# A change to a kernel

A Trainium2 kernel in Tile for eight cores. Each change is traced through the code before it is run; then its result is given, and at the end why.

## The inputs

From the reference program:

~~~python
D_MODEL = 1024
BATCH = 1
SEQ = 256
DEPTH = 1
D_RNN = 1024
RG_BLOCKS = 4
RG_BW = D_RNN // RG_BLOCKS
CONV_W = 4
RG_C = 8.0
N_HEADS = 16
N_KV = 4
HEAD_DIM = 64
HPG = N_HEADS // N_KV
CMP_LEN = 32
CMP_STRIDE = 16
CMP_HID = 256
SEL_LEN = 64
SEL_TOPN = 16
WINDOW = 512
Q_BLK = 64
D_FF = -(-8 * D_MODEL // (3 * 256)) * 256
EPS = 1e-6
FORCE_SCORE = 1e6
Q_W = N_HEADS * HEAD_DIM
KV_W = N_KV * HEAD_DIM
IN_SPLITS = (D_RNN, D_RNN, Q_W, KV_W, KV_W, KV_W, KV_W, KV_W, KV_W, 3 * N_HEADS, 2 * D_MODEL)
D_IN = sum(IN_SPLITS)
kernel_name = "hawk_nsa_parallel_gated_hybrid"
_drawn_inputs = setup_float32
def setup_float32(seed: int = 0) -> dict:
    key = jax.random.key(0)
    ks = jax.random.split(key, 32)
    f32 = jnp.float32
    L = DEPTH
    def nrm(k, shape, fan_in):
        return jax.random.normal(k, shape, f32) * (fan_in ** -0.5)
    a0 = jax.random.uniform(ks[8], (L, D_RNN), f32, 0.9, 0.999)
    return {
        "x": jax.random.normal(ks[0], (BATCH, SEQ, D_MODEL), f32),
        "norm1": 1.0 + 0.02 * jax.random.normal(ks[1], (L, D_MODEL), f32),
        "w_in": nrm(ks[2], (L, D_MODEL, D_IN), D_MODEL),
        "conv_w": nrm(ks[3], (L, CONV_W, D_RNN), CONV_W),
        "conv_b": 0.01 * jax.random.normal(ks[4], (L, D_RNN), f32),
        "rg_wa": nrm(ks[5], (L, RG_BLOCKS, RG_BW, RG_BW), RG_BW),
        "rg_ba": 0.01 * jax.random.normal(ks[6], (L, D_RNN), f32),
        "rg_wi": nrm(ks[7], (L, RG_BLOCKS, RG_BW, RG_BW), RG_BW),
        "rg_bi": 0.01 * jax.random.normal(ks[9], (L, D_RNN), f32),
        "rg_lambda": jnp.log(a0) - jnp.log1p(-a0),
        "q_norm": 1.0 + 0.02 * jax.random.normal(ks[10], (L, HEAD_DIM), f32),
        "k_norm": 1.0 + 0.02 * jax.random.normal(ks[11], (L, 3, HEAD_DIM), f32),
        "cmp_pos_k": 0.02 * jax.random.normal(ks[12], (L, CMP_LEN, HEAD_DIM), f32),
        "cmp_pos_v": 0.02 * jax.random.normal(ks[13], (L, CMP_LEN, HEAD_DIM), f32),
        "cmp_k_w1": nrm(ks[14], (L, CMP_LEN * HEAD_DIM, CMP_HID), CMP_LEN * HEAD_DIM),
        "cmp_k_w2": nrm(ks[15], (L, CMP_HID, HEAD_DIM), CMP_HID),
        "cmp_v_w1": nrm(ks[16], (L, CMP_LEN * HEAD_DIM, CMP_HID), CMP_LEN * HEAD_DIM),
        "cmp_v_w2": nrm(ks[17], (L, CMP_HID, HEAD_DIM), CMP_HID),
        "w_rg_out": nrm(ks[18], (L, D_RNN, D_MODEL), D_RNN),
        "w_nsa_out": nrm(ks[19], (L, Q_W, D_MODEL), Q_W),
        "w_o": nrm(ks[20], (L, D_MODEL, D_MODEL), D_MODEL),
        "norm2": 1.0 + 0.02 * jax.random.normal(ks[21], (L, D_MODEL), f32),
        "w_gate": nrm(ks[22], (L, D_MODEL, D_FF), D_MODEL),
        "w_up": nrm(ks[23], (L, D_MODEL, D_FF), D_MODEL),
        "w_down": nrm(ks[24], (L, D_FF, D_MODEL), D_FF),
    }
def setup_float32(seed=0):
    import zlib
    import numpy as np
    out = dict(_drawn_inputs(seed))
    spreads = {}
    factors = {'norm1': 6.776,
     'conv_b': 7.174,
     'rg_ba': 38.505,
     'rg_bi': 34.521,
     'q_norm': 8.0,
     'k_norm': 8.0,
     'cmp_pos_k': 41.208,
     'cmp_pos_v': 64.0,
     'norm2': 13.037}
    for name, (base, spread) in spreads.items():
        noise = np.random.default_rng([zlib.crc32(name.encode()), seed]).standard_normal(out[name].shape)
        drawn = base * np.exp(spread * noise) if base else spread * noise
        out[name] = __import__('jax').numpy.asarray(drawn.astype(out[name].dtype))
    for name, factor in factors.items():
        out[name] = (out[name] * factor).astype(out[name].dtype)
    return out
def setup_inputs():
    return {k: jnp.asarray(v).astype(jnp.bfloat16) for k, v in setup_float32(0).items()}
~~~

## The kernel

This version passes the check below. Parts that the changes do not touch are left out, as marked.

~~~python
import contextlib
import concourse.bass as bass
from concourse import mybir
from concourse.masks import make_identity
F32 = mybir.dt.float32
BF = mybir.dt.bfloat16
ALU = mybir.AluOpType
ACTF = mybir.ActivationFunctionType
AX = mybir.AxisListType
C8 = ("core_a", "core_b", "hbm")
C4 = ("core_a", "core_b")
GROUPS = [list(range(8))]
def input_shard_spec():
    return {
        "conv_w": (None, None, C4),
        "conv_b": (None, C4),
        "rg_wa": (None, C4, None, "hbm"),
        "rg_wi": (None, C4, None, "hbm"),
        "rg_ba": (None, C8),
        "rg_bi": (None, C8),
        "rg_lambda": (None, C8),
        "w_rg_out": (None, C8, None),
# ... lines 23 to 29 left out
def kernel(tc, ins, outs):
    nc = tc.nc
    V, S, G, T, SP = nc.vector, nc.scalar, nc.gpsimd, nc.tensor, nc.sync
# ... lines 33 to 43 left out
    ):
        def ps(shape, dt=F32, name="p", tag="a"):
            pool = {"a": pool_a, "s": pool_s, "r": pool_r, "c": pool_c}[tag]
            return pool.tile(shape, dt, name=name, tag=tag)
        order = contextlib.ExitStack()
        order.enter_context(tc.manual_schedule())
        xin = act.tile([128, 2, 1024], BF, name="xin")
        prow1 = cst.tile([8, 128], BF, name="prow1")
        prowA = cst.tile([12, 128], BF, name="prowA")
        prowB = cst.tile([36, 128], BF, name="prowB")
        g2c = cst.tile([128, 1], BF, name="g2c")
        lamc = cst.tile([128, 1], BF, name="lamc")
        SP.dma_start(out=xin[:, 0], in_=x[0, 0:128])
        S.dma_start(out=xin[:, 1], in_=x[0, 128:256])
        S.dma_start(out=prow1[:], in_=ins["norm1"][0].rearrange("(k p) -> k p", p=128))
        S.dma_start(out=lamc[:], in_=ins["rg_lambda"][0].rearrange("(p o) -> p o", o=1))
        sp_pid = SP.snap(SP.partition_id())
        sp_grp = SP.snap(sp_pid // 2)
        ident = cst.tile([128, 128], BF, name="ident")
        make_identity(nc, ident[:])
        one1 = cst.tile([128, 2], F32, name="one1")
        V.memset(one1[:], 1.0)
        V.memset(prowB[:], 0.0)
        ones = cst.tile([128, 128], BF, name="ones")
        V.memset(ones[:], 1.0)
        wz = cst.tile([128, 512], BF, name="wz")
        V.memset(wz[:], 0.0)
        def preload(func, after, name):
            d = cst.tile([128, 1], F32, name=name)
            S.activation(out=d[:], in_=after, func=func, scale=0.0, bias=1.0)
        def warm(n, tag="r"):
            p = ps([128, 512], name="pwarm", tag=tag)
            for _ in range(n):
                T.matmul(p[:], lhsT=ones[:], rhs=wz[:], start=True, stop=True)
        preload(ACTF.Softplus, one1[:, 0:1], "dm0")
        for dst, src in ((prowA[0:8, :], ins["conv_w"][0].rearrange("w (h p) -> (w h) p", p=128)),
# ... lines 80 to 82 left out
                         (prowB[1:2, :], ins["k_norm"][0, 1:3].rearrange("(o a) d -> o (a d)", o=1)),
                         (prowB[2:3, 0:64], ins["k_norm"][:, 0])):
            G.dma_start(out=dst, in_=src)
        wi = w_in.rearrange("(k p) n -> p k n", p=128)
        w_q = wts.tile([128, 8, 128], BF, name="w_q")
        w_nat = wts.tile([128, 8, 304], BF, name="w_nat")
        w_rx = wts.tile([128, 8, 256], BF, name="w_rx")
        w_ry = wts.tile([128, 8, 128], BF, name="w_ry")
        w_kv = wts.tile([128, 8, 2, 64], BF, name="w_kv")
        w_mg = wts.tile([128, 8, 2, 128], BF, name="w_mg")
        KV0 = 3072
        w_c1 = wts.tile([128, 2, 16, 256], BF, name="w_c1")
        w_c2 = wts.tile([128, 2, 2, 64], BF, name="w_c2")
        w_a = wts.tile([128, 2, 2, 128], BF, name="w_a")
        w_ro = wts.tile([128, 1024], BF, name="w_ro")
        w_no = wts.tile([128, 1024], BF, name="w_no")
# ... lines 99 to 123 left out
        xcol = act.tile([128, 2, 128], BF, name="xcol")
        SP.dma_start(out=xcol[:], in_=x[0, :, bass.ds(sp_pid * 128, 128)].rearrange("(i p) n -> p i n", p=128))
        w_o = wts.tile([128, 8, 128], BF, name="w_o")
        SP.dma_start(out=w_o[:], in_=ins["w_o"][0].rearrange("(k p) n -> p k n", p=128))
        w_g = wts.tile([128, 8, 352], BF, name="w_g")
        w_u = wts.tile([128, 8, 352], BF, name="w_u")
        w_d = wts.tile([128, 2, 1024], BF, name="w_d")
        w_d2 = wts.tile([96, 1024], BF, name="w_d2")
        SP.dma_start(out=w_g[:, 0:4], in_=ins["w_gate"][0, 0:512].rearrange("(k p) n -> p k n", p=128))
        mhalf = cst.tile([128, 8], F32, name="mhalf")
        V.memset(mhalf[:], -0.5)
        qz = act.tile([128, 4, 256], BF, name="qz")
        V.memset(qz[:], 0.0)
        perm = cst.tile([128, 128], BF, name="perm")
        V.tensor_copy(perm[:, 0:64], ident[:, 64:128])
        V.tensor_copy(perm[:, 64:128], ident[:, 0:64])
        bones = cst.tile([128, 2], BF, name="bones")
# ... lines 141 to 143 left out
        mask = cst.tile([128, 128], BF, name="mask")
# ... lines 145 to 147 left out
        zx = act.tile([128, 2, 260], BF, name="zx")
        V.memset(zx[:, :, 0:3], 0.0)
        cb = ps([128, 512], name="cb", tag="c")
        warm(4)
        par1 = cst.tile([128, 8], F32, name="par1")
        ssx = act.tile([128, 2], F32, name="ssx")
        sq = tmp.tile([128, 1024], BF, name="sq")
        S.activation(out=sq[:], in_=xin[:, 0, :], func=ACTF.Square, accum_out=ssx[:, 0:1])
        pTs = [ps([128, 2, 256], BF, name="pT", tag=t) for t in "sssr"]
        def x_trans(i):
            for k in range(8):
                T.transpose(pTs[k // 2][:, k % 2, i * 128:(i + 1) * 128], xin[:, i, k * 128:(k + 1) * 128], ident[:])
        def pT(k):
            return pTs[k // 2][:, k % 2, :]
# ... lines 162 to 165 left out
        sq = tmp.tile([128, 1024], BF, name="sq")
        V.tensor_tensor_reduce(out=sq[:], in0=xin[:, 1, :], in1=xin[:, 1, :], scale=1.0, scalar=0.0,
                               op0=ALU.mult, op1=ALU.add, accum_out=ssx[:, 1:2])
        V.tensor_copy(par1[:], pps1[:])
        V.tensor_scalar(out=ssx[:], in0=ssx[:], scalar1=1.0 / 1024, scalar2=1e-6, op0=ALU.mult, op1=ALU.add)
        rsx = act.tile([128, 2], F32, name="rsx")
        G.tensor_tensor(out=rsx[:], in0=ssx[:], in1=mhalf[:, 0:2], op=ALU.pow)
        eqk = act.tile([128, 2], F32, name="eqk")
        V.tensor_scalar(out=eqk[:], in0=ssx[:], scalar1=1e-6, scalar2=None, op0=ALU.mult)
        hT = act.tile([128, 8, 256], BF, name="hT")
        def projT(w, name, tag="a", p=None, ks=range(8)):
            if p is None:
                p = ps([128, 256], name=name, tag=tag)
            for k in ks:
                T.matmul(p if isinstance(p, bass.AP) else p[:], lhsT=w(k), rhs=hT[:, k, :], start=(k == 0), stop=(k == 7))
            return p
        sp = cst.tile([128, 1], F32, name="sp")
        S.activation(out=sp[:], in_=lamc[:], func=ACTF.Softplus, scale=-1.0)
        pq = ps([128, 256], name="pq")
        for a in range(4):
            S.activation(out=hT[:, a, :], in_=pT(a), func=ACTF.Copy, scale=par1[:, a:a + 1])
            V.tensor_scalar(out=hT[:, a + 4, :], in0=pT(a + 4), scalar1=par1[:, a + 4:a + 5], scalar2=None, op0=ALU.mult)
            for k in (a, a + 4):
                T.matmul(pq[:], lhsT=w_q[:, k, :], rhs=hT[:, k, :], start=(k == 0), stop=(k == 7))
        sp4 = cst.tile([128, 2], F32, name="sp4")
        hrs = act.tile([128, 2], F32, name="hrs")
        dg = act.tile([128, 2, 2, 128], BF, name="dg")
        Rb = act.tile([128, 256], F32, name="Rb")
        parA = cst.tile([128, 12], F32, name="parA")
        parB = cst.tile([128, 36], F32, name="parB")
        gk = cst.tile([128, 2], F32, name="gk")
        hb = cst.tile([128, 2], F32, name="hb")
        cdiag = cst.tile([128, 8, 128], BF, name="cdiag")
        ident2 = cst.tile([128, 128], BF, name="ident2")
        g2h = cst.tile([128, 1], F32, name="g2h")
        cmask = cst.tile([128, 2, 15], BF, name="cmask")
        cval = cst.tile([128, 2], F32, name="cval")
        gtv = act.tile([128, 2, 2], F32, name="gtv")
        posb = cst.tile([128, 32], BF, name="posb")
        kcT = act.tile([128, 15], BF, name="kcT")
        vc = act.tile([128, 64], BF, name="vc")
        pcT = act.tile([128, 4, 128], BF, name="pcT")
        pcn = act.tile([128, 4, 16], BF, name="pcn")
        G.affine_select(out=mask[:], in_=mask[:], compare_op=ALU.is_ge, fill=-1e30, base=0,
                        pattern=[[-1, 128]], channel_multiplier=1)
        pA, pB, pR = cb[:, 208:220], cb[:, 220:256], cb[:, 256:512]
        def params_a():
            T.matmul(pA, lhsT=prowA[:], rhs=ident[0:12, 0:12], start=True, stop=True)
            V.tensor_copy(parA[:], pA)
            V.tensor_scalar(out=sp4[:, 0:1], in0=sp[:], scalar1=4.0, scalar2=None, op0=ALU.mult)
            V.tensor_scalar(out=sp4[:, 1:2], in0=sp[:], scalar1=-4.0, scalar2=None, op0=ALU.mult)
            V.tensor_scalar(out=hb[:], in0=parA[:, 10:12], scalar1=0.5, scalar2=None, op0=ALU.mult)
        def params_b():
            T.matmul(pB, lhsT=prowB[:], rhs=ident[0:36, 0:36], start=True, stop=True)
        def params_b2():
            S.copy(parB[:], pB)
            S.copy(posb[:], pB[:, 4:36])
        def params_gk(m):
            if m == 0:
                G.tensor_scalar(out=gk[:, 0:1], in0=parB[:, 0:1], scalar1=parB[:, 1:2], scalar2=0.125, op0=ALU.mult, op1=ALU.mult)
            else:
                G.tensor_scalar(out=gk[:, 1:2], in0=parB[:, 0:1], scalar1=parB[:, 2:3], scalar2=0.125, op0=ALU.mult, op1=ALU.mult)
        def params_2():
            V.tensor_scalar(out=g2h[:], in0=g2c[:], scalar1=0.5, scalar2=None, op0=ALU.mult)
        def diag_r():
            for i in range(2):
                V.tensor_scalar(out=dg[:, 0, i, :], in0=ident[:], scalar1=rsx[:, i:i + 1], scalar2=None, op0=ALU.mult)
            for i in range(2):
                V.scalar_tensor_tensor(out=dg[:, 1, i, :], in0=ident[:], scalar=rsx[:, i:i + 1], in1=dg[:, 0, i, :],
                                       op0=ALU.mult, op1=ALU.subtract)
        def bcast_r():
            for l in range(2):
                T.matmul(pR, lhsT=ones[:], rhs=dg[:, l].rearrange("p a b -> p (a b)"), start=(l == 0), stop=(l == 1))
            S.copy(Rb[:], pR)
        qsq = act.tile([128, 256], BF, name="qsq")
        def q_ev():
            V.tensor_copy(qz[0:64, 0, :], pq[0:64, :])
            V.tensor_copy(qz[64:128, 3, :], pq[64:128, :])
        rq = act.tile([128, 2, 2], F32, name="rq")
        rq0 = act.tile([128, 4], F32, name="rq0")
        pqss = []
        def q_swap():
            pqs = ps([128, 256], name="pqs", tag="s")
            T.matmul(pqs[:], lhsT=perm[:], rhs=qz[:, 0, :], start=True, stop=False)
            T.matmul(pqs[:], lhsT=perm[:], rhs=qz[:, 3, :], start=False, stop=True)
            pqss.append(pqs)
        def q_rms():
            prq = ps([128, 4], name="prq", tag="s")
            for i in range(2):
                T.matmul(prq[:, 2 * i:2 * i + 2], lhsT=qsq[:, i * 128:(i + 1) * 128], rhs=bones[:], start=True, stop=True)
            for i in range(2):
                V.tensor_scalar(out=rq0[:, 2 * i:2 * i + 2], in0=prq[:, 2 * i:2 * i + 2], scalar1=1.0 / 64,
                                scalar2=eqk[:, i:i + 1], op0=ALU.mult, op1=ALU.add)
        kT = act.tile([128, 256], BF, name="kT")
        vN = act.tile([128, 2, 128], BF, name="vN")
        gth = act.tile([128, 2, 48], F32, name="gth")
        ssk = act.tile([128, 4], F32, name="ssk")
        rk = act.tile([128, 4], F32, name="rk")
        gt = act.tile([128, 2, 3, 2], F32, name="gt")
        pns = []
        def nat(i, ks=range(8)):
            if len(pns) <= i:
                pns.append(ps([128, 304], name="pnat", tag="s"))
            for k in ks:
                T.matmul(pns[i][:], lhsT=hT[:, k, i * 128:(i + 1) * 128], rhs=w_nat[:, k, :], start=(k == 0), stop=(k == 7))
        def nat_ev(i):
            p = pns[i]
            if i == 0:
                kk = tmp.tile([128, 128], F32, name="kk")
                V.tensor_copy(kk[:], p[:, 0:128])
            for a in range(2):
                sk = tmp.tile([128, 64], BF, name="sk")
                if i == 1:
                    S.activation(out=sk[:], in_=p[:, a * 64:(a + 1) * 64], func=ACTF.Square, accum_out=ssk[:, 2 + a:3 + a])
                    continue
                V.tensor_tensor_reduce(out=sk[:], in0=kk[:, a * 64:(a + 1) * 64], in1=kk[:, a * 64:(a + 1) * 64], scale=1.0, scalar=0.0,
                                       op0=ALU.mult, op1=ALU.add, accum_out=ssk[:, 2 * i + a:2 * i + a + 1])
            V.tensor_scalar(out=ssk[:, 2 * i:2 * i + 2], in0=ssk[:, 2 * i:2 * i + 2], scalar1=1.0 / 64,
                            scalar2=eqk[:, i:i + 1], op0=ALU.mult, op1=ALU.add)
        def nat_v(i):
            V.tensor_scalar(out=vN[:, i, :], in0=pns[i][:, 128:256], scalar1=rsx[:, i:i + 1], scalar2=None, op0=ALU.mult)
        def nat_g(i):
            S.activation(out=gth[:, i, :], in_=pns[i][:, 256:304], func=ACTF.Tanh, scale=hrs[:, i:i + 1])
        kns = []
        def k_norm(i):
            kn = tmp.tile([128, 128], BF, name="kn")
            for a in range(2):
                V.tensor_scalar(out=kn[:, a * 64:(a + 1) * 64], in0=pns[i][:, a * 64:(a + 1) * 64],
                                scalar1=rk[:, 2 * i + a:2 * i + a + 1], scalar2=None, op0=ALU.mult)
            kns.append(kn)
        pks = []
        def k_trans(i):
            if not pks:
                pks.append(ps([128, 256], BF, name="pk", tag="r"))
            T.transpose(pks[0][:, i * 128:(i + 1) * 128], kns[i][:], ident[:])
        def k_ev():
            V.tensor_scalar(out=kT[:], in0=pks[0][:], scalar1=gk[:, 0:1], scalar2=None, op0=ALU.mult)
        def gates():
            for i in range(2):
                V.tensor_scalar(out=gt[:, i], in0=gth[:, i, :].rearrange("p (b h) -> p b h", b=3)[:, :, bass.ds(v_pid * 2, 2)],
                                scalar1=0.5, scalar2=0.5, op0=ALU.mult, op1=ALU.add)
            V.tensor_tensor(out=gtv[:], in0=gt[:, :, 0, :], in1=cval[:].unsqueeze(2).to_broadcast([128, 2, 2]), op=ALU.mult)
        sums = act.tile([128, 2, 4], F32, name="sums")
        mx = act.tile([128, 2, 4], F32, name="mx")
        nb = act.tile([128, 2, 4], F32, name="nb")
        P0 = act.tile([128, 4, 128], BF, name="P0")
        P1 = act.tile([128, 4, 256], BF, name="P1")
        rs = act.tile([128, 2, 4], F32, name="rs")
        PT0 = act.tile([128, 4, 128], BF, name="PT0")
        PT1 = act.tile([128, 4, 2, 128], BF, name="PT1")
        sps = []
        def scores0(h):
            if h == 0:
                sps.append(ps([128, 4, 128], name="s0", tag="s"))
            s0 = sps[0]
            for c in (2 * h, 2 * h + 1):
                T.matmul(s0[:, c, :], lhsT=qz[:, c, 0:128], rhs=kT[:, 0:128], start=True, stop=False)
                T.matmul(s0[:, c, :], lhsT=ident[:], rhs=mask[:], start=False, stop=True)
        def scores1(h):
            s = ps([128, 2, 256], name="s1", tag="s")
            sps.append(s)
            for a in range(2):
                T.matmul(s[:, a, :], lhsT=qz[:, 2 * h + a, 128:256], rhs=kT[:], start=True, stop=False)
                T.matmul(s[:, a, 128:256], lhsT=ident[:], rhs=mask[:], start=False, stop=True)
        def smax(i, h, cs=None):
            c0, n = (0, 2) if cs is None else (cs, 1)
            b0 = 2 * h if i == 0 else 0
            V.reduce_max(out=mx[:, i, 2 * h + c0:2 * h + c0 + n], in_=sps[(1 + h) * i][:, b0 + c0:b0 + c0 + n], axis=AX.X)
        def snb(i, h):
            V.tensor_scalar(out=nb[:, i, 2 * h:2 * h + 2], in0=mx[:, i, 2 * h:2 * h + 2], scalar1=rq[:, i, h:h + 1],
                            scalar2=-1.0, op0=ALU.mult, op1=ALU.mult)
        def sexp(i, c):
            h, a = c // 2, c % 2
            src = sps[0][:, c, :] if i == 0 else sps[1 + h][:, a, :]
            dst = P0[:, c, :] if i == 0 else P1[:, c, :]
            S.activation(out=dst, in_=src, func=ACTF.Exp, scale=rq[:, i, h:h + 1], bias=nb[:, i, c:c + 1],
                         accum_out=sums[:, i, c:c + 1])
        def prs(i, h):
            hs_ = (0, 1) if i == 0 else (h,)
            c0, c1 = 2 * hs_[0], 2 * hs_[-1] + 2
            V.reciprocal(rs[:, i, c0:c1], sums[:, i, c0:c1])
        def pscale(i, cs, E):
            P = P0 if i == 0 else P1
            for c in cs:
                E.tensor_scalar(out=P[:, c, :], in0=P[:, c, :], scalar1=rs[:, i, c:c + 1],
                                scalar2=gt[:, i, 1 + c % 2, c // 2:c // 2 + 1], op0=ALU.mult, op1=ALU.mult)
        rsg = act.tile([128, 2], F32, name="rsg")
        def pscale_s(h):
            V.tensor_tensor(out=rsg[:], in0=rs[:, 1, 2 * h:2 * h + 2], in1=gt[:, 1, 1:3, h], op=ALU.mult)
            for a in range(2):
                S.activation(out=P1[:, 2 * h + a, :], in_=P1[:, 2 * h + a, :], func=ACTF.Copy, scale=rsg[:, a:a + 1])
        pts = {}
        def ptrans(i, h):
            if i == 0:
                pt = ps([128, 4, 128], BF, name="pt0", tag="s")
                for c in range(4):
                    T.transpose(pt[:, c, :], P0[:, c, :], ident[:])
            else:
                pt = ps([128, 2, 2, 128], BF, name="pt1", tag="s")
                for a in range(2):
                    for b in range(2):
                        T.transpose(pt[:, a, b, :], P1[:, 2 * h + a, b * 128:(b + 1) * 128], ident[:])
            pts[i, h] = pt
        def ptev(i, h, E):
            dst = PT0[:] if i == 0 else PT1[:, 2 * h:2 * h + 2]
            (E.copy if E is S else E.tensor_copy)(dst, pts[i, h][:])
        xr = act.tile([128, 2, 256], BF, name="xr")
        thg = act.tile([128, 2, 256], F32, name="thg")
        av = act.tile([128, 256], F32, name="av")
        tl = act.tile([128, 256], F32, name="tl")
        a2 = act.tile([128, 256], F32, name="a2")
        m2 = act.tile([128, 256], F32, name="m2")
        u = act.tile([128, 256], F32, name="u")
        hs = act.tile([128, 256], F32, name="hs")
        zy = act.tile([128, 256], F32, name="zy")
        y2 = act.tile([128, 256], F32, name="y2")
        zh = act.tile([128, 256], F32, name="zh")
        ua = act.tile([128, 256], BF, name="ua")
        rxs = []
        def rg_x(hf):
            p = projT(lambda k: w_rx[:, k, hf * 128:(hf + 1) * 128], "prx", tag="ar"[hf])
            rxs.append(p)
        def rg_zx(hf):
            p = rxs[hf]
            V.tensor_tensor(out=zx[:, hf, 3:259], in0=p[:], in1=Rb[:], op=ALU.mult)
        def rg_conv(hf):
            pc = ps([128, 256], name="pc", tag="ra"[hf])
            for j in range(4):
                T.matmul(pc[:], lhsT=cdiag[:, 2 * j + hf, :], rhs=zx[:, hf, j:j + 256], start=(j == 0), stop=(j == 3))
            V.tensor_scalar(out=xr[:, hf, :], in0=pc[:], scalar1=parA[:, 8 + hf:9 + hf], scalar2=None, op0=ALU.add)
        def rg_gate(m):
            p = ps([128, 256], name="pg", tag="r")
            for k in range(2):
                T.matmul(p[:], lhsT=w_a[:, m, k, :], rhs=xr[:, k, :], start=(k == 0), stop=(k == 1))
            S.activation(out=thg[:, m, :], in_=p[:], func=ACTF.Tanh, scale=0.5, bias=hb[:, m:m + 1])
        def rg_a1():
            S.activation(out=av[:], in_=thg[:, 0, :], func=ACTF.Exp, scale=sp4[:, 1:2], bias=sp4[:, 1:2])
            S.activation(out=tl[:], in_=thg[:, 0, :], func=ACTF.Tanh, scale=sp4[:, 0:1], bias=sp4[:, 0:1])
        def rg_a2():
            V.tensor_tensor(out=a2[:], in0=av[:], in1=av[:], op=ALU.mult)
        def rg_a3():
            V.scalar_tensor_tensor(out=m2[:], in0=a2[:], scalar=1.0, in1=tl[:], op0=ALU.add, op1=ALU.mult)
        def rg_ui():
            V.scalar_tensor_tensor(out=u[:], in0=thg[:, 1, :], scalar=1.0,
                                   in1=xr[:, bass.ds(v_half, 1), :].rearrange("p o t -> p (o t)"), op0=ALU.add, op1=ALU.mult)
        def rg_sqrt():
            S.activation(out=m2[:], in_=m2[:], func=ACTF.Sqrt, scale=1.0 / 16)
        def rg_scan():
            G.memset(m2[:, 0:1], 0.25)
            G.tensor_tensor(out=u[:], in0=u[:], in1=m2[:], op=ALU.mult)
        def rg_hs():
            V.tensor_tensor_scan(out=hs[:], data0=av[:], data1=u[:], initial=0.0, op0=ALU.mult, op1=ALU.add)
        SQC = 0.044715 ** 0.5
        GC = 0.7978845608028654
        def rg_y(ks):
            p = projT(lambda k: w_ry[:, k, :], "pry", tag="r", p=rxs[2] if len(rxs) > 2 else None, ks=ks)
            if len(rxs) < 3:
                rxs.append(p)
        def rg_y1():
            V.tensor_tensor(out=zy[:], in0=rxs[2][:], in1=Rb[:], op=ALU.mult)
        def rg_y2():
            S.activation(out=y2[:], in_=zy[:], func=ACTF.Square, scale=SQC)
        def rg_y2b():
            V.scalar_tensor_tensor(out=y2[:], in0=y2[:], scalar=1.0, in1=zy[:], op0=ALU.add, op1=ALU.mult)
        def rg_zh():
            G.tensor_tensor(out=zh[:], in0=zy[:], in1=hs[:], op=ALU.mult)
        def rg_y3():
            S.activation(out=y2[:], in_=y2[:], func=ACTF.Tanh, scale=GC)
        def rg_u():
            V.scalar_tensor_tensor(out=ua[:], in0=y2[:], scalar=1.0, in1=zh[:], op0=ALU.add, op1=ALU.mult)
        def out_proj(w, act_in, dst, dst_r, tags, h, between=lambda: None):
            for q in range(2):
                p = ps([128, 4, 128], name="po", tag=tags[q])
                for n in range(4):
                    T.matmul(p[:, n, :], lhsT=w[:, (4 * q + n) * 128:(4 * q + n + 1) * 128],
                             rhs=act_in[:, h * 128:(h + 1) * 128], start=True, stop=True)
                if q == 0:
                    V.tensor_copy(dst[h][:, 0:4], p[:])
                    between()
                else:
                    S.copy(dst[h][:, 4:8], p[:])
            xchg(dst_r[h], dst[h][:], rearrange="R p S t -> S p R t")
        ya = [act.tile([128, 8, 128], BF, name=f"ya{i}") for i in range(2)]
        ya_r = [act.tile([128, 8, 128], BF, name=f"ya_r{i}") for i in range(2)]
        yb = [act.tile([128, 8, 128], BF, name=f"yb{i}") for i in range(2)]
        yb_r = [act.tile([128, 8, 128], BF, name=f"yb_r{i}") for i in range(2)]
        hps = [cb[:, 0:30].rearrange("p (c n) -> p c n", c=2)]
        pc2 = cb[:, 64:128]
        pkt = cb[0:64, 160:175]
        sc = cb[:, 256:316].rearrange("p (a b c) -> p a b c", a=2, b=2)
        hid2 = act.tile([128, 2, 2, 15], F32, name="hid2")
        hidb = act.tile([128, 2, 2, 15], BF, name="hidb")
        kcs = act.tile([128, 64], BF, name="kcs")
        kch = act.tile([128, 64], F32, name="kch")
        ssc = act.tile([128, 2], F32, name="ssc")
        e4 = act.tile([128, 4, 15], F32, name="e4")
        st4 = act.tile([128, 4], F32, name="st4")
        st5 = act.tile([128, 4], F32, name="st5")
        kv2 = [act.tile([128, 256], BF, name=f"kv2{m}") for m in range(2)]
        cps = []
        def cmp_z():
            cps.append(projT(lambda k: w_kv[:, k].rearrange("p a b -> p (a b)"), "pkc"))
        def cmp_lo(m):
            r = slice(64 * m, 64 * m + 64)
            V.tensor_tensor(out=kv2[m][r, :], in0=cps[0][r, :], in1=Rb[r, :], op=ALU.mult)
        def cmp_sh(m):
            p = ps([128, 256], name="psh")
            a, b = slice(64 * m, 64 * m + 64), slice(64 - 64 * m, 128 - 64 * m)
            T.matmul(p[b, 0:255], lhsT=ident[a, a], rhs=kv2[m][a, 1:256], start=True, stop=True)
            cps.append(p)
        def cmp_hi(m):
            b = slice(64 - 64 * m, 128 - 64 * m)
            (S.copy if m else V.tensor_copy)(kv2[m][b, 0:255], cps[1 + m][b, 0:255])
        def cmp_pos(m, cs=(0, 1)):
            if m == 1:
                hps.append(ps([128, 2, 15], name="hidv", tag="r"))
            for c in cs:
                for j in range(16):
                    T.matmul(hps[m][:, c, :], lhsT=w_c1[:, m, j, c * 128:(c + 1) * 128],
                             rhs=posb[:, 16 * m + j:16 * m + j + 1].to_broadcast([128, 15]), start=(c == 0 and j == 0), stop=False)
        def cmp_hid(m, cs=(0, 1)):
            for c in cs:
                for j in range(16):
                    T.matmul(hps[m][:, c, :], lhsT=w_c1[:, m, j, c * 128:(c + 1) * 128], rhs=kv2[m][:, 2 * j:2 * j + 225:16],
                             start=False, stop=(c == 1 and j == 15))
        def cmp_g1(m):
            S.activation(out=hid2[:, m], in_=hps[m][:] if m else hps[m], func=ACTF.Square, scale=SQC)
        def cmp_g2(m):
            V.scalar_tensor_tensor(out=hid2[:, m], in0=hid2[:, m], scalar=1.0, in1=hps[m][:] if m else hps[m], op0=ALU.add, op1=ALU.mult)
        def cmp_g3(m):
            S.activation(out=hid2[:, m], in_=hid2[:, m], func=ACTF.Tanh, scale=GC)
        def cmp_g4(m):
            V.scalar_tensor_tensor(out=hidb[:, m], in0=hid2[:, m], scalar=1.0, in1=hps[m][:] if m else hps[m], op0=ALU.add, op1=ALU.mult)
        kcn = act.tile([128, 64], BF, name="kcn")
        def cmp_w2(m):
            dst = pc2[0:15, :] if m == 0 else cb[0:15, 400:464]
            for c in range(2):
                T.matmul(dst, lhsT=hidb[:, m, c, :], rhs=w_c2[:, m, c, :], start=(c == 0), stop=(c == 1))
        def cmp_vc():
            S.activation(out=vc[0:15, :], in_=cb[0:15, 400:464], func=ACTF.Copy, scale=0.5)
        def cmp_kn():
            V.tensor_scalar(out=kch[0:15, :], in0=pc2[0:15, :], scalar1=0.5, scalar2=None, op0=ALU.mult)
            V.tensor_tensor_reduce(out=kcs[0:15, :], in0=kch[0:15, :], in1=kch[0:15, :], scale=1.0, scalar=0.0,
                                   op0=ALU.mult, op1=ALU.add, accum_out=ssc[0:15, 0:1])
            V.tensor_scalar(out=ssc[0:15, 0:1], in0=ssc[0:15, 0:1], scalar1=1.0 / 64, scalar2=1e-6, op0=ALU.mult, op1=ALU.add)
            G.tensor_tensor(out=ssc[0:15, 1:2], in0=ssc[0:15, 0:1], in1=mhalf[0:15, 0:1], op=ALU.pow)
        def cmp_kt():
            V.tensor_scalar(out=kcn[0:15, :], in0=kch[0:15, :], scalar1=ssc[0:15, 1:2], scalar2=None, op0=ALU.mult)
            T.matmul(pkt, lhsT=kcn[0:15, :], rhs=ident[0:15, 0:15], start=True, stop=True)
            S.activation(out=kcT[0:64, :], in_=pkt, func=ACTF.Copy, scale=gk[0:64, 1:2])
        def cmp_s():
            for i in range(2):
                for h in range(2):
                    T.matmul(sc[:, i, h, :], lhsT=qz[:, 2 * h, i * 128:(i + 1) * 128], rhs=kcT[:], start=True, stop=False)
                    T.matmul(sc[:, i, h, :], lhsT=ident[:], rhs=cmask[:, i, :], start=False, stop=True)
        def bc15(a):
            return a.unsqueeze(2).to_broadcast([128, 4, 15])
        def cmp_m1():
            V.tensor_tensor(out=e4[:], in0=sc.rearrange("p a b c -> p (a b) c"), in1=bc15(rq[:].rearrange("p a b -> p (a b)")), op=ALU.mult)
        def cmp_m2():
            V.reduce_max(out=st4[:], in_=e4[:], axis=AX.X)
        def cmp_m3():
            V.tensor_tensor(out=e4[:], in0=e4[:], in1=bc15(st4[:]), op=ALU.subtract)
            S.activation(out=e4[:], in_=e4[:], func=ACTF.Exp)
        def cmp_m4():
            V.reduce_sum(out=st5[:], in_=e4[:], axis=AX.X)
        def cmp_m5():
            V.tensor_tensor(out=e4[:], in0=e4[:], in1=bc15(gtv[:].rearrange("p i h -> p (i h)")), op=ALU.mult)
            V.reciprocal(st5[:], st5[:])
        def cmp_m6():
            V.tensor_tensor(out=pcn[:, :, 0:15], in0=e4[:], in1=bc15(st5[:]), op=ALU.mult)
        def cmp_pt():
            pct = ps([16, 4, 128], name="pct", tag="c")
            for c in range(4):
                T.matmul(pct[:, c, :], lhsT=pcn[:, c, :], rhs=ident[:], start=True, stop=True)
            V.tensor_copy(pcT[0:16, 0:2], pct[:, 0:2])
            S.copy(pcT[0:16, 2:4], pct[:, 2:4])
        oT = act.tile([128, 256], BF, name="oT")
        ovs = []
        def pv_main():
            po = ps([128, 2, 128], name="pov")
            ovs.append(po)
            pv_pt(po)
        def pv_c():
            po = ovs[0]
            for i in range(2):
                for h in range(2):
                    T.matmul(po[64 * h:64 * h + 64, i, :], lhsT=vc[:], rhs=pcT[:, 2 * i + h, :], start=False, stop=(i == 1))
            V.tensor_copy(oT[:], po[:].rearrange("p a b -> p (a b)"))
        def pv_pt(po):
            rr = [slice(64 * h, 64 * h + 64) for h in range(2)]
            for h in range(2):
                for a in range(2):
                    T.matmul(po[rr[h], 0, :], lhsT=vN[:, 0, a * 64:(a + 1) * 64], rhs=PT0[:, 2 * h + a, :], start=(a == 0), stop=False)
            for h in range(2):
                for a in range(2):
                    for b in range(2):
                        T.matmul(po[rr[h], 1, :], lhsT=vN[:, b, a * 64:(a + 1) * 64], rhs=PT1[:, 2 * h + a, b, :], start=False, stop=False)
        mgz = act.tile([128, 2, 256], F32, name="mgz")
        mgt = act.tile([128, 2, 256], BF, name="mgt")
        pmgs = []
        def mg(m, ks=range(8)):
            if not pmgs:
                pmgs.append(ps([128, 2, 256], name="pmg"))
            projT(lambda k: w_mg[:, k, m, :], "pmg", p=pmgs[0][:, m], ks=ks)
        def mg_ev(m):
            V.tensor_tensor(out=mgz[:, m, :], in0=pmgs[0][:, m], in1=Rb[:], op=ALU.mult)
            S.activation(out=mgt[:, m, :], in_=mgz[:, m, :], func=ACTF.Tanh, scale=0.5)
        t_r = [act.tile([128, 8, 128], BF, name=f"t_r{i}") for i in range(2)]
        h2r = [act.tile([128, 8, 128], BF, name=f"h2r{i}") for i in range(2)]
        sq_r = act.tile([128, 8, 2], F32, name="sq_r")
        TOK = ((0, 128), (128, 64), (192, 64))
        yd_r = [act.tile([128, 8, n], BF, name=f"yd_r{i}") for i, (_, n) in enumerate(TOK)]
        fr = [act.tile([n, 8, 128], BF, name=f"fr{i}") for i, (_, n) in enumerate(TOK)]
        dsts = [*ya_r, *yb_r, *t_r, *h2r, sq_r, *yd_r, *fr]
        cc = stack.enter_context(tc.collective(replica_groups=GROUPS, shared_outs=[d[:] for d in dsts], sems=len(dsts)))
        def xchg(dst, src, **pat):
            sem = cc.sems[[d is dst for d in dsts].index(True)]
            inc = cc.remote_dma_broadcast_einops(dst[:], src, remote_sem=sem, **pat)
            cc.wait_inc(sem, inc, acquire=[dst[:]])
        S.activation(out=qsq[:], in_=pq[:], func=ACTF.Square)
        diag_r()
        params_a()
# ... lines 589 to 593 left out
        for r in (0, 2, 4, 6):
            S.activation(out=cdiag[:, r, :], in_=ident[:], func=ACTF.Copy, scale=parA[:, r:r + 1])
        rg_zx(0)
        for r in (1, 3, 5, 7):
# ... lines 598 to 611 left out
                            base=128 * i - 31, pattern=[[0, 1]], channel_multiplier=1)
        G.tensor_scalar(out=ident2[:], in0=ident[:], scalar1=2.0, scalar2=None, op0=ALU.mult)
        preload(ACTF.Exp, sp[:], "dm1")
        rg_conv(0)
        rg_conv(1)
        V.tensor_copy(qz[64:128, 1, :], pqss[0][64:128, :])
        S.copy(qz[0:64, 2, :], pqss[0][0:64, :])
        q_rms()
        nat(0, (0, 1, 2, 3))
        rg_gate(0)
        rg_gate(1)
        nat(0, (4, 5, 6, 7))
        nat(1)
        params_b()
        rg_a1()
        V.tensor_scalar(out=hrs[:], in0=rsx[:], scalar1=0.5, scalar2=None, op0=ALU.mult)
        G.tensor_tensor(out=rq[:].rearrange("p a b -> p (a b)"), in0=rq0[:], in1=mhalf[:, 0:4], op=ALU.pow)
        nat_ev(0)
        G.tensor_tensor(out=rk[:, 0:2], in0=ssk[:, 0:2], in1=mhalf[:, 0:2], op=ALU.pow)
        nat_g(0)
        rg_a2()
        rg_ui()
        nat_ev(1)
        params_b2()
        params_gk(0)
        G.tensor_tensor(out=rk[:, 2:4], in0=ssk[:, 2:4], in1=mhalf[:, 0:2], op=ALU.pow)
        params_gk(1)
        nat_g(1)
        k_norm(0)
        cmp_z()
        rg_a3()
        cmp_lo(0)
        cmp_pos(0)
        cmp_sh(0)
        k_norm(1)
        rg_sqrt()
        preload(ACTF.Exp, m2[:, 1:2], "dm2")
        rg_scan()
        cmp_hi(0)
        k_trans(0)
        k_trans(1)
        cmp_hid(0, (0,))
        k_ev()
        cmp_lo(1)
        scores0(0)
        nat_v(0)
        cmp_hid(0, (1,))
        scores0(1)
        cmp_sh(1)
        smax(0, 0)
        snb(0, 0)
        cmp_g1(0)
        sexp(0, 0)
        nat_v(1)
        cmp_g2(0)
        scores1(0)
        smax(0, 1)
        snb(0, 1)
        scores1(1)
        rg_y((0, 1))
        cmp_g3(0)
        sexp(0, 1)
        sexp(0, 2)
        sexp(0, 3)
        cmp_g4(0)
        smax(1, 0, 0)
        cmp_w2(0)
        rg_y((2, 3, 4, 5, 6, 7))
        cmp_hi(1)
        cmp_kn()
        smax(1, 0, 1)
        snb(1, 0)
        sexp(1, 0)
        sexp(1, 1)
        gates()
        prs(0, 0)
        pscale(0, (0, 1, 2, 3), G)
        cmp_pos(1)
        cmp_kt()
        smax(1, 1)
        snb(1, 1)
        cmp_hid(1, (0,))
        cmp_s()
        cmp_hid(1, (1,))
        sexp(1, 2)
        sexp(1, 3)
        cmp_m1()
        cmp_m2()
        cmp_g1(1)
        cmp_m3()
        prs(1, 0)
        pscale(1, (0,), V)
        cmp_g2(1)
        cmp_g3(1)
        prs(1, 1)
        cmp_m4()
        cmp_m5()
        cmp_m6()
        pscale_s(1)
        cmp_g4(1)
        cmp_w2(1)
        pscale(1, (1,), V)
        ptrans(0, 0)
        ptev(0, 0, S)
        cmp_vc()
        ptrans(1, 0)
        cmp_pt()
        ptev(1, 0, V)
        ptrans(1, 1)
        ptev(1, 1, S)
        mg(0)
        rg_y1()
        rg_y2()
        rg_hs()
        rg_zh()
        pv_main()
        pv_c()
        rg_y2b()
        rg_y3()
        out_proj(w_no, oT, yb, yb_r, "rs", 0, rg_u)
        out_proj(w_no, oT, yb, yb_r, "rs", 1)
        mg(1, (0, 1, 2, 3))
# ... lines 734 to 740 left out
        params_2()
        preload(ACTF.Silu, mgt[:, 1, 255:256], "dm3")
        tx = [act.tile([128, 128], BF, name=f"tx{h}") for h in range(2)]
        t2 = [act.tile([128, 128], F32, name=f"t2{h}") for h in range(2)]
        t1 = [act.tile([128, 128], F32, name=f"t1{h}") for h in range(2)]
        h2 = [act.tile([128, 128], BF, name=f"h2{h}") for h in range(2)]
        x1q = [act.tile([128, 128], BF, name=f"x1q{h}") for h in range(2)]
        x1b = [act.tile([128, 128], BF, name=f"x1b{h}") for h in range(2)]
        ssl = act.tile([128, 2], F32, name="ssl")
        r2 = act.tile([128, 2, 2], F32, name="r2")
        def merge(m, src, dst, h, tag):
            p = ps([128, 128], name="psum8", tag=tag)
            for r in range(8):
                T.matmul(p[:], lhsT=ident[:], rhs=src[h][:, r], start=(r == 0), stop=(r == 7))
            V.scalar_tensor_tensor(out=dst[h][:], in0=mgt[:, m, h * 128:(h + 1) * 128], scalar=1.0, in1=p[:], op0=ALU.add, op1=ALU.mult)
        px1 = [None, None]
        def resid(h):
            px1[h] = ps([128, 128], name="px1", tag="s")
            T.matmul(px1[h][:], lhsT=xcol[:, h, :], rhs=ident2[:], start=True, stop=False)
        def tsum(h):
            V.tensor_tensor(out=tx[h][:], in0=t1[h][:], in1=t2[h][:], op=ALU.add)
            xchg(t_r[h], tx[h][:], repeat="R p t -> S p R t")
        pn = ps([128, 2, 256], name="pn", tag="c")
        def w_out(h):
            for k in range(8):
                T.matmul(px1[h][:], lhsT=w_o[:, k, :], rhs=t_r[h][:, k, :], start=False, stop=(k == 7))
            V.tensor_scalar(out=h2[h][:], in0=px1[h][:], scalar1=g2h[:, 0:1], scalar2=None, op0=ALU.mult)
            xchg(h2r[h], h2[h][:], repeat="R p t -> S p R t")
            S.activation(out=x1q[h][:], in_=px1[h][:], func=ACTF.Square, scale=0.5)
        def norm_s(h):
            T.matmul(pn[:, h, 128:129], lhsT=x1q[h][:], rhs=ones[:, 0:1], start=True, stop=True)
            V.tensor_copy(ssl[:, h:h + 1], pn[:, h, 128:129])
        def norm():
            xchg(sq_r, ssl[:], repeat="R p o -> S p R o")
            for h in range(2):
                V.tensor_scalar(out=x1b[h][:], in0=px1[h][:], scalar1=0.5, scalar2=None, op0=ALU.mult)
            V.reduce_sum(out=r2[:, 0], in_=sq_r[:].rearrange("p r o -> p o r"), axis=AX.X)
            V.tensor_scalar(out=r2[:, 0], in0=r2[:, 0], scalar1=1.0 / 1024, scalar2=1e-6, op0=ALU.mult, op1=ALU.add)
            G.tensor_tensor(out=r2[:, 1], in0=r2[:, 0], in1=mhalf[:, 0:2], op=ALU.pow)
        merge(1, yb_r, t2, 0, "r")
        resid(0)
# ... lines 782 to 788 left out
        SP.dma_start(out=w_u[:, 0:4], in_=ins["w_up"][0, 0:512].rearrange("(k p) n -> p k n", p=128))
        warm(4)
        w_out(0)
        w_out(1)
# ... lines 793 to 800 left out
        norm()
        warm(1)
        fm = (128, 128, 96)
        sg = [act.tile([128, 352], F32, name=f"sg{h}") for h in range(2)]
        ff = [act.tile([128, 352], BF, name=f"ff{h}") for h in range(2)]
        ffT = [act.tile([128, 3, 128], BF, name=f"ffT{h}") for h in range(2)]
        def ffn(p, w, h, ks=range(8)):
            for k in ks:
                T.matmul(p[:], lhsT=h2r[h][:, k, :], rhs=w[:, k, :], start=(k == 0), stop=(k == 7))
        def gate_(h):
            S.activation(out=sg[h][:], in_=pgs[h][:], func=ACTF.Silu, scale=r2[:, 1, h:h + 1])
        def up_(h):
            V.scalar_tensor_tensor(out=ff[h][:], in0=pus[h][:], scalar=r2[:, 1, h:h + 1], in1=sg[h][:], op0=ALU.mult, op1=ALU.mult)
        def ff_t(h):
            p = ps([128, 3, 128], BF, name="pft", tag="r")
            for f in range(3):
                T.transpose(p[0:fm[f], f, :], ff[h][:, f * 128:f * 128 + fm[f]], ident[:])
            V.tensor_copy(ffT[h][:, 0:2], p[:, 0:2])
            S.copy(ffT[h][0:96, 2], p[0:96, 2])
        def wdn(f, n):
            return (w_d[:, f] if f < 2 else w_d2[:])[:, n * 128:(n + 1) * 128]
        yd = [act.tile([128, 8, n], BF, name=f"yd{i}") for i, (_, n) in enumerate(TOK)]
        pds = {}
        def down(i, qs=(0, 1)):
            t0, nt = TOK[i]
            if i not in pds:
                if i != 1:
                    pds[i] = [(ps([128, 4, nt], name="pdn", tag="sc"[i // 2]), 0, 4), (ps([128, 4, nt], name="pdn", tag="sa"[i // 2]), 4, 8)]
                else:
                    pds[i] = [(ps([128, 8, 64], name="pdn", tag="s"), 0, 8)]
            for p, n0, n1 in [pds[i][q] for q in qs if q < len(pds[i])]:
                for f in range(3):
                    for n in range(n0, n1):
                        T.matmul(p[:, n - n0, :], lhsT=wdn(f, n), rhs=ffT[i > 0][0:fm[f], f, t0 % 128:t0 % 128 + nt],
                                 start=(f == 0 and n == n0), stop=(f == 2 and n == n1 - 1))
        def down_ev(i):
            if i != 1:
                V.tensor_copy(yd[i][:, 0:4], pds[i][0][0][:])
                S.copy(yd[i][:, 4:8], pds[i][1][0][:])
            else:
                V.tensor_copy(yd[i][:], pds[i][0][0][:])
            xchg(yd_r[i], yd[i][:], rearrange="R p S t -> S p R t")
# ... lines 843 to 861 left out
        down_ev(2)
        warm(2)
        for i, (t0, nt) in enumerate(TOK):
            pf = ps([128, 128], name="pf", tag="a")
# ... lines 866 to 868 left out
            fo = act.tile([nt, 128], BF, name=f"fo{i}")
# ... lines 870 to 874 left out
~~~

## The check

Each version is built for the chip and then run in the instruction-level simulator with its race detector on. The run must end, and the outputs must be finite and agree with the reference within bounds. A version can fail by a data race, a semaphore race, a deadlock, NaN or inf, wrong values, a read of memory that it has not written, or a refusal by the build. The simulator fills memory that was never written with NaN and refuses most reads of bytes that still belong to an earlier tile. Tile gives a tile its slot at its first write; tiles of one tag take their slots in the order in which the code first writes them, while other ready work may be reordered; a deadlock over slots is found when the kernel is built. The race detector takes semaphore waits and drains, with what follows from them, as order. Queue order serves between TensorE's matmuls and transposes, except in the row-tile case below; on another engine it does not order a compute instruction's write after an earlier compute instruction's read, whatever the distance. It also counts as data races, when nothing orders them, two engines on one PSUM bank and 32-partition quadrant, reads included; two matmuls from different row tiles of one tiling mode into one bank and quadrant; and two Pool instructions in which different Q7 cores both read or both write the same 16 partitions, the cores being counted from each operand's start partition. A wait on an engine's compute instruction covers its earlier compute instructions. Most reads of SBUF or PSUM bytes last written under another tensor's name are refused, padding included.

## Change 1, to the kernel above

~~~diff
--- before.py
+++ after.py
@@ -270,14 +270,10 @@
                 T.matmul(pns[i][:], lhsT=hT[:, k, i * 128:(i + 1) * 128], rhs=w_nat[:, k, :], start=(k == 0), stop=(k == 7))
         def nat_ev(i):
             p = pns[i]
-            if i == 0:
-                kk = tmp.tile([128, 128], F32, name="kk")
-                V.tensor_copy(kk[:], p[:, 0:128])
+            kk = tmp.tile([128, 128], F32, name="kk")
+            V.tensor_copy(kk[:], p[:, 0:128])
             for a in range(2):
                 sk = tmp.tile([128, 64], BF, name="sk")
-                if i == 1:
-                    S.activation(out=sk[:], in_=p[:, a * 64:(a + 1) * 64], func=ACTF.Square, accum_out=ssk[:, 2 + a:3 + a])
-                    continue
                 V.tensor_tensor_reduce(out=sk[:], in0=kk[:, a * 64:(a + 1) * 64], in1=kk[:, a * 64:(a + 1) * 64], scale=1.0, scalar=0.0,
                                        op0=ALU.mult, op1=ALU.add, accum_out=ssk[:, 2 * i + a:2 * i + a + 1])
             V.tensor_scalar(out=ssk[:, 2 * i:2 * i + 2], in0=ssk[:, 2 * i:2 * i + 2], scalar1=1.0 / 64,
@@ -287,19 +283,20 @@
         def nat_g(i):
             S.activation(out=gth[:, i, :], in_=pns[i][:, 256:304], func=ACTF.Tanh, scale=hrs[:, i:i + 1])
         kns = []
-        def k_norm(i):
-            kn = tmp.tile([128, 128], BF, name="kn")
-            for a in range(2):
+        def k_norm(i, as_=(0, 1)):
+            if len(kns) <= i:
+                kns.append(tmp.tile([128, 128], BF, name="kn"))
+            kn = kns[i]
+            for a in as_:
                 V.tensor_scalar(out=kn[:, a * 64:(a + 1) * 64], in0=pns[i][:, a * 64:(a + 1) * 64],
                                 scalar1=rk[:, 2 * i + a:2 * i + a + 1], scalar2=None, op0=ALU.mult)
-            kns.append(kn)
         pks = []
         def k_trans(i):
             if not pks:
                 pks.append(ps([128, 256], BF, name="pk", tag="r"))
             T.transpose(pks[0][:, i * 128:(i + 1) * 128], kns[i][:], ident[:])
-        def k_ev():
-            V.tensor_scalar(out=kT[:], in0=pks[0][:], scalar1=gk[:, 0:1], scalar2=None, op0=ALU.mult)
+        def k_ev(i):
+            V.tensor_scalar(out=kT[:, i * 128:(i + 1) * 128], in0=pks[0][:, i * 128:(i + 1) * 128], scalar1=gk[:, 0:1], scalar2=None, op0=ALU.mult)
         def gates():
             for i in range(2):
                 V.tensor_scalar(out=gt[:, i], in0=gth[:, i, :].rearrange("p (b h) -> p b h", b=3)[:, :, bass.ds(v_pid * 2, 2)],
@@ -456,7 +453,6 @@
         hid2 = act.tile([128, 2, 2, 15], F32, name="hid2")
         hidb = act.tile([128, 2, 2, 15], BF, name="hidb")
         kcs = act.tile([128, 64], BF, name="kcs")
-        kch = act.tile([128, 64], F32, name="kch")
         ssc = act.tile([128, 2], F32, name="ssc")
         e4 = act.tile([128, 4, 15], F32, name="e4")
         st4 = act.tile([128, 4], F32, name="st4")
@@ -504,13 +500,10 @@
         def cmp_vc():
             S.activation(out=vc[0:15, :], in_=cb[0:15, 400:464], func=ACTF.Copy, scale=0.5)
         def cmp_kn():
-            V.tensor_scalar(out=kch[0:15, :], in0=pc2[0:15, :], scalar1=0.5, scalar2=None, op0=ALU.mult)
-            V.tensor_tensor_reduce(out=kcs[0:15, :], in0=kch[0:15, :], in1=kch[0:15, :], scale=1.0, scalar=0.0,
-                                   op0=ALU.mult, op1=ALU.add, accum_out=ssc[0:15, 0:1])
-            V.tensor_scalar(out=ssc[0:15, 0:1], in0=ssc[0:15, 0:1], scalar1=1.0 / 64, scalar2=1e-6, op0=ALU.mult, op1=ALU.add)
-            G.tensor_tensor(out=ssc[0:15, 1:2], in0=ssc[0:15, 0:1], in1=mhalf[0:15, 0:1], op=ALU.pow)
+            S.activation(out=kcs[0:15, :], in_=pc2[0:15, :], func=ACTF.Square, scale=0.5, accum_out=ssc[0:15, 0:1])
+            G.tensor_scalar(out=ssc[0:15, 1:2], in0=ssc[0:15, 0:1], scalar1=64e-6, scalar2=-0.5, op0=ALU.add, op1=ALU.pow)
         def cmp_kt():
-            V.tensor_scalar(out=kcn[0:15, :], in0=kch[0:15, :], scalar1=ssc[0:15, 1:2], scalar2=None, op0=ALU.mult)
+            V.tensor_scalar(out=kcn[0:15, :], in0=pc2[0:15, :], scalar1=ssc[0:15, 1:2], scalar2=4.0, op0=ALU.mult, op1=ALU.mult)
             T.matmul(pkt, lhsT=kcn[0:15, :], rhs=ident[0:15, 0:15], start=True, stop=True)
             S.activation(out=kcT[0:64, :], in_=pkt, func=ACTF.Copy, scale=gk[0:64, 1:2])
         def cmp_s():
@@ -621,104 +614,108 @@
         rg_gate(0)
         rg_gate(1)
         nat(0, (4, 5, 6, 7))
-        nat(1)
-        params_b()
         rg_a1()
         V.tensor_scalar(out=hrs[:], in0=rsx[:], scalar1=0.5, scalar2=None, op0=ALU.mult)
         G.tensor_tensor(out=rq[:].rearrange("p a b -> p (a b)"), in0=rq0[:], in1=mhalf[:, 0:4], op=ALU.pow)
         nat_ev(0)
         G.tensor_tensor(out=rk[:, 0:2], in0=ssk[:, 0:2], in1=mhalf[:, 0:2], op=ALU.pow)
-        nat_g(0)
+        preload(ACTF.Sqrt, tl[:, 0:1], "dms")
+        params_b()
+        cmp_z()
         rg_a2()
-        rg_ui()
-        nat_ev(1)
+        cmp_lo(0)
+        nat(1, (0, 1, 2, 3))
+        cmp_sh(0)
+        rg_a3()
         params_b2()
         params_gk(0)
-        G.tensor_tensor(out=rk[:, 2:4], in0=ssk[:, 2:4], in1=mhalf[:, 0:2], op=ALU.pow)
-        params_gk(1)
-        nat_g(1)
-        k_norm(0)
-        cmp_z()
-        rg_a3()
-        cmp_lo(0)
-        cmp_pos(0)
-        cmp_sh(0)
-        k_norm(1)
         rg_sqrt()
         preload(ACTF.Exp, m2[:, 1:2], "dm2")
-        rg_scan()
+        nat(1, (4, 5, 6, 7))
+        cmp_pos(0)
         cmp_hi(0)
+        k_norm(0)
         k_trans(0)
-        k_trans(1)
-        cmp_hid(0, (0,))
-        k_ev()
+        cmp_hid(0)
+        nat_ev(1)
+        G.tensor_tensor(out=rk[:, 2:4], in0=ssk[:, 2:4], in1=mhalf[:, 0:2], op=ALU.pow)
+        k_ev(0)
+        params_gk(1)
         cmp_lo(1)
         scores0(0)
+        cmp_g1(0)
+        nat_g(0)
+        nat_g(1)
         nat_v(0)
-        cmp_hid(0, (1,))
+        cmp_g2(0)
+        cmp_g3(0)
+        smax(0, 0)
         scores0(1)
         cmp_sh(1)
-        smax(0, 0)
+        warm(1, "s")
+        k_norm(1, (0,))
         snb(0, 0)
-        cmp_g1(0)
+        k_norm(1, (1,))
+        cmp_g4(0)
         sexp(0, 0)
+        sexp(0, 1)
+        smax(0, 1)
+        k_trans(1)
+        cmp_w2(0)
+        cmp_kn()
+        k_ev(1)
+        snb(0, 1)
         nat_v(1)
-        cmp_g2(0)
-        scores1(0)
-        smax(0, 1)
-        snb(0, 1)
-        scores1(1)
+        cmp_hi(1)
         rg_y((0, 1))
-        cmp_g3(0)
-        sexp(0, 1)
         sexp(0, 2)
         sexp(0, 3)
-        cmp_g4(0)
+        scores1(0)
         smax(1, 0, 0)
-        cmp_w2(0)
-        rg_y((2, 3, 4, 5, 6, 7))
-        cmp_hi(1)
-        cmp_kn()
+        scores1(1)
+        cmp_kt()
         smax(1, 0, 1)
+        gates()
         snb(1, 0)
+        smax(1, 1)
+        cmp_pos(1)
+        cmp_s()
         sexp(1, 0)
         sexp(1, 1)
-        gates()
+        cmp_m1()
+        snb(1, 1)
         prs(0, 0)
         pscale(0, (0, 1, 2, 3), G)
-        cmp_pos(1)
-        cmp_kt()
-        smax(1, 1)
-        snb(1, 1)
-        cmp_hid(1, (0,))
-        cmp_s()
-        cmp_hid(1, (1,))
+        cmp_m2()
+        cmp_hid(1)
+        rg_ui()
+        rg_scan()
         sexp(1, 2)
-        sexp(1, 3)
-        cmp_m1()
-        cmp_m2()
+        cmp_m3()
         cmp_g1(1)
-        cmp_m3()
         prs(1, 0)
         pscale(1, (0,), V)
+        sexp(1, 3)
         cmp_g2(1)
         cmp_g3(1)
-        prs(1, 1)
+        rg_y((2, 3, 4, 5, 6, 7))
+        pscale(1, (1,), V)
         cmp_m4()
         cmp_m5()
+        cmp_g4(1)
+        prs(1, 1)
         cmp_m6()
-        pscale_s(1)
-        cmp_g4(1)
         cmp_w2(1)
-        pscale(1, (1,), V)
+        pscale(1, (2,), V)
+        pscale(1, (3,), V)
         ptrans(0, 0)
         ptev(0, 0, S)
         cmp_vc()
         ptrans(1, 0)
+        ptev(1, 0, S)
         cmp_pt()
-        ptev(1, 0, V)
         ptrans(1, 1)
-        ptev(1, 1, S)
+        ptev(1, 1, V)
         mg(0)
         rg_y1()
         rg_y2()
~~~

### Trace

1. The diff in order.
 - `nat_ev`: the ScalarE branch for i=1 goes; both trips copy to `kk` (tmp) and reduce on VectorE into `ssk`.
 - `k_norm` takes `as_` and makes `kn` once per i; `k_ev` takes i and evacuates 128 columns.
 - `kch` goes; `cmp_kn` becomes a ScalarE Square plus a Pool add/pow; `cmp_kt` reads `pc2` directly.
 - The call list is reordered: `nat(1)` is split, `preload(ACTF.Sqrt, ..., "dms")` and `warm(1, "s")` are added, `pscale_s(1)` is replaced by `pscale(1, (2,), V)` and `(3,)`, `rg_ui` and `rg_scan` move late, `ptev(1,0)` and `ptev(1,1)` swap engines.
 - PSUM tags touched: a, s, r, c.

2. `nat_ev(1)`. `kk[:]` is written from `p[:, 0:128]` before both reduces. The accumulators are `ssk[:, 2:3]` and `ssk[:, 3:4]`, then columns 2:4 are scaled by 1/64 and `eqk[:, 1:2]` is added. Both reduce inputs are the same SBUF tile from partition 0, so one quadrant. The call stands after `nat(1, (4, 5, 6, 7))`, whose k=7 matmul carries `stop`. `rk[:, 2:4]` follows, and `k_norm(1, ...)` comes after that. `kk` needs no second slot: both reduces that read the first `kk` stand in `nat_ev(0)`, before the write in `nat_ev(1)`. Values match.

3. `nat(1)` split. The first call sees `len(pns)` = 1 and appends; the second sees 2 and reuses. k=0 starts, k=1..7 accumulate. Could another start clear these bits midway? Only `cmp_sh(0)` (tag a) and no s-tile stand between, and two live tiles do not share a bank.

4. `k_norm`/`k_trans`/`k_ev`. Trip 0: `kns[0]` gets both halves, the transpose writes `pk` columns 0:128, and `k_ev(0)` reads those with `gk[:, 0:1]`, set by `params_gk(0)` earlier. Trip 1: halves a=0 and a=1 are both issued before `k_trans(1)`, then `k_ev(1)` fills `kT[:, 128:256]`. `scores0` reads `kT[:, 0:128]` only; `scores1` reads all of it and stands after `k_ev(1)`. The second transpose clears bits of `pk`'s bank, not data. The `k_ev(0)` read against that write is one tile on one bank, and Tile serializes the pair.

5. Slots. The pool lines are left out, but the old code bounds them: `pTs` uses s three times and r once together; `pkc` and `psh` are live together in a; `hidv` and `pry` in r; `cb` in c. With 8 banks that gives a=2, s=3, r=2, c=1.
 - s: `pnat0` A, `pnat1` B, `s0` C. Does `warm(1, "s")` find a slot? `pnat0`'s last reader is `nat_v(0)`, written earlier (`nat_ev(0)`, `k_norm(0)`, `nat_g(0)` also), so A frees. The warm tile is never read, so its matmul releases it. `scores1(0)` and `scores1(1)` then take A and B: `nat_v(1)`, the last reader of `pnat1`, precedes both. `pt0` takes C after `sexp(0, 3)`; the two `pt1` follow the `s1` readers.
 - r: the gates free before `pk`; `pry` takes the other slot; `hidv` needs `pk`, whose last reader `k_ev(1)` is earlier.
 - a: `pkc`, `psh0`; then `psh1` comes after `cmp_lo(1)` and `cmp_hi(0)`. `pmg` and `pov` come later as before.
 - c: `pct` needs `cb` free; `cmp_vc` is the last reader and precedes `cmp_pt`.
 No tile waits on a later-written release.

6. The `cb` bits. Per the Trainium skill's PSUM page, a first matmul clears bits of the whole bank in the quadrants written. Does any start in `cb` fall inside the `hps[0]` group? `params_b` precedes `cmp_pos(0)`. Between it and `cmp_hid(0)` are only `cmp_hi(0)`, `k_norm(0)` and `k_trans(0)`, none into `cb`. `cmp_w2(0)` starts after `cmp_g4(0)`. Clearing leaves data, so `pc2` survives until `cmp_kt`: pkt is columns 160:175, pc2 is 64:128, `cmp_s` uses 256:316 and follows. Each `cmp_s` pair is consecutive. `hidv` has its own bank, so `cmp_s` between `cmp_pos(1)` and `cmp_hid(1)` does not reach it.

7. `cmp_kn` arithmetic. With x = `pc2`, the Square gives sum(x²/4) = S into `ssc[:, 0:1]`. Pool gives (S + 64e-6)^-0.5 = (64(S/64 + 1e-6))^-0.5 = r/8. `cmp_kt` forms x · r/8 · 4 = (x/2) · r, the old `kcn`. Pool's operands are SBUF from partition 0 on rows 0:15; PSUM is read by ScalarE and VectorE. Is Pool's `tensor_scalar` with `pow` accepted? The Trainium skill does not say; `pow` as a Pool `tensor_tensor` op and Pool `tensor_scalar` with a pointer and an immediate both stand in the passing code, while this pairing does not. No printed line refuses it, and this remains residual risk.

8. Compressed branch. `kv2[0]` rows 0:64 come from `cmp_lo(0)`, rows 64:128 from `cmp_hi(0)`; the largest column read is 30+224=254, within 0:255. For m=1, `cmp_lo(1)`, `cmp_sh(1)` and `cmp_hi(1)` all precede `cmp_hid(1)`. `cps` indices stay 0,1,2. `posb` from `params_b2` precedes `cmp_pos(0)`. `params_gk(1)` precedes `cmp_kt`. `gates()` comes after both `nat_g` and before `cmp_m5` and `pscale`.

9. Softmax order. `smax(0,0)`, `snb(0,0)`, then `sexp(0,0)` and `(0,1)`; `smax(0,1)`, `snb(0,1)`, then `sexp(0,2)` and `(0,3)`. For i=1: `smax(1,0,0)` reads `sps[1]` after `scores1(0)`; `smax(1,1)` reads `sps[2]` after `scores1(1)`; `snb(1,1)` precedes `sexp(1,2)`; `sexp(1,3)` precedes `prs(1,1)`, then `pscale` for c=2 and c=3. `pscale` multiplies by rs and gt[:, 1, 1+c%2, c//2], the same product as the removed `pscale_s`. `rsg` is left without accesses, so nothing reads it.

10. RG path. `dms` reads `tl` after `rg_a1` wrote it. `rg_a2`, `rg_a3`, `rg_sqrt` keep their order. `rg_ui` writes `u` before `rg_scan` multiplies it by `m2`, and `rg_hs` follows later. `dm2` reads `m2[:, 1:2]`; Pool's memset touches column 0. `rg_y` continues in `rxs[2]` with k=2..7, own bank.

11. Row tiles. `pkt` contracts 15 rows at row 0, and no other matmul into `cb` sits at another row tile. The `psh` matmuls write opposite halves of tiles ordered by Tile's releases.

12. Forecast: no order, slot, bit or value fault follows from the printed lines. The riskiest new access is `cmp_kt`'s late read of `pc2`, closed by `cmp_s()` standing after `cmp_kt()` and writing other columns. The Pool `pow` form is the remaining doubt, so a pass is expected.

Verdict before the run: it passes the check (chance of passing: 82 in 100).

### Result

The version was refused by the build.

~~~text
AssertionError: tensor_scalar on nc.gpsimd: op0=add and op1=pow must each be one of bypass, add, subtract, mult, max, min, is_equal, is_gt, is_ge, is_le, is_lt, the Pool engine's TENSOR_SCALAR op set (neuron-cc: NCC_IXCG966 "Instruction engine check failed (Pool)"; a bit-vector op pair is a Vector-engine-only form there, NCC_IBIR766). not_equal and the bit-vector ops run on nc.vector.tensor_scalar; divide, pow, mod and abs_max on neither engine's tensor_scalar
~~~

## Trying a fix

Step 7 left this as residual risk: in `cmp_kn`, Pool's `tensor_scalar` pairs `op0=add` with `op1=pow`, and the message's Pool set lacks `pow`. Neither engine's `tensor_scalar` takes it, so VectorE must add 64e-6 and Pool's accepted `tensor_tensor` must raise to `mhalf`. No other printed `tensor_scalar` uses `pow`.

~~~diff
--- before.py
+++ after.py
@@ -502,5 +502,6 @@
         def cmp_kn():
             S.activation(out=kcs[0:15, :], in_=pc2[0:15, :], func=ACTF.Square, scale=0.5, accum_out=ssc[0:15, 0:1])
-            G.tensor_scalar(out=ssc[0:15, 1:2], in0=ssc[0:15, 0:1], scalar1=64e-6, scalar2=-0.5, op0=ALU.add, op1=ALU.pow)
+            V.tensor_scalar(out=ssc[0:15, 0:1], in0=ssc[0:15, 0:1], scalar1=64e-6, scalar2=None, op0=ALU.add)
+            G.tensor_tensor(out=ssc[0:15, 1:2], in0=ssc[0:15, 0:1], in1=mhalf[0:15, 0:1], op=ALU.pow)
         def cmp_kt():
             V.tensor_scalar(out=kcn[0:15, :], in0=pc2[0:15, :], scalar1=ssc[0:15, 1:2], scalar2=4.0, op0=ALU.mult, op1=ALU.mult)
~~~

The add stays in place on `ssc[0:15, 0:1]`, and the `pow` takes the form that the passing kernel used there, so the result is still (S + 64e-6)^-0.5 and `cmp_kt`'s factor 4.0 still fits. No tile is added, and Tile orders the ScalarE, VectorE and Pool accesses. The build had stopped early, so a slot or ordering fault in the reordered call list could still show; the printed slots recount cleanly, which favours a pass. Chance of passing: 85 in 100.

The patched version passed the check.

The run confirms that the build takes the split form and that the outputs agree; the patched version was not run on a chip. The patch cures the fault for the check and gives up only the one-instruction form on Pool. "VectorE must add 64e-6" is too strong: `add` is in the Pool set, so `G.tensor_scalar` with `scalar2=None` was another candidate, untried. "The printed slots recount cleanly" rests on left-out pool lines.

## Why change 1 failed

The rule comes from the message: each op of a Pool `tensor_scalar` must belong to that instruction's own set, whatever other Pool instructions accept. Before change 1, `cmp_kn` kept to it: VectorE did the scale and add, and `G.tensor_tensor` took its exponent from `mhalf`, which `V.memset(mhalf[:], -0.5)` fills.

On a chip. The build refuses this version, so no program exists and nothing reaches a chip.

The trace in hindsight. Step 7 reached the line, found "No printed line refuses it", and let it through. The printed kernel gave a warning: every printed power on the chip goes through `G.tensor_tensor` with the constant tile `mhalf`, even where an add of 1e-6 stands just before it on VectorE, as for `rsx`. A whole tile held for -0.5 suggests that the immediate form was not available; the message then gave the full op set.

Step 5's "8 banks that gives a=2, s=3, r=2, c=1" is inferred, since the pool lines are left out. Its conclusion that no tile waits on a later-written release holds: the patched version has the same slot order and was built without a deadlock, though that does not prove the counts. Step 12 ranked the `pc2` read above this line.

To carry over. When a change writes a Pool `tensor_scalar`, with one op or two, check each op against that instruction's own op set; a `pow` that passes in `G.tensor_tensor` with an exponent tile is not thereby legal as an op of `tensor_scalar`, and by the message it is legal on neither engine's.
